# A change to a kernel

A Trainium2 kernel in raw Bass. Each change is traced through the code before it is run; then its result is given, and at the end why.

## The inputs

From the reference program:

~~~python
D_MODEL = 1024
BATCH = 1
SEQ = 256
DEPTH = 2
MLSTM_HEADS = 4
MLSTM_QK_DIM = 128
MLSTM_V_DIM = 256
MLSTM_CHUNK = 64
CONV_K = 4
SB_HEADS = 16
SB_HEAD_DIM = D_MODEL // SB_HEADS
Q_BLOCK = 128
N_EXPERTS = 64
TOP_K = 8
N_GROUPS = 8
TOPK_GROUPS = 4
EXPERT_FF = 128
SHARED_FF = 256
ROUTED_SCALE = 2.5
EPS = 1e-6
MLSTM_QK = MLSTM_HEADS * MLSTM_QK_DIM
MLSTM_V = MLSTM_HEADS * MLSTM_V_DIM
SB_WIDTH = SB_HEADS * SB_HEAD_DIM
IN_WIDTH = 2 * MLSTM_QK + 2 * MLSTM_V + 2 * MLSTM_HEADS + 3 * SB_WIDTH + 2 * D_MODEL
kernel_name = 'hybrid_mlstm_stickbreak_moe'
_drawn_inputs = setup_inputs
def setup_inputs(seed: int = 0) -> dict:
    key = jax.random.key(seed)
    ks = jax.random.split(key, 24)
    nrm = lambda k, shape, sc: jax.random.normal(k, shape, jnp.float32) * sc
    E, F, FS = N_EXPERTS, EXPERT_FF, SHARED_FF
    return {
        'x': nrm(ks[0], (BATCH, SEQ, D_MODEL), 1.0),
        'c': nrm(ks[1], (BATCH, D_MODEL), 1.0),
        'ada_w': nrm(ks[2], (DEPTH, D_MODEL, 6 * D_MODEL), 0.5 * D_MODEL ** -0.5),
        'ada_b': nrm(ks[3], (DEPTH, 6 * D_MODEL), 0.02),
        'norm1_w': 1.0 + nrm(ks[4], (DEPTH, D_MODEL), 0.05),
        'w_in': nrm(ks[5], (DEPTH, D_MODEL, IN_WIDTH), D_MODEL ** -0.5),
        'conv_w': nrm(ks[6], (DEPTH, CONV_K, 2 * MLSTM_QK), CONV_K ** -0.5),
        'conv_b': nrm(ks[7], (DEPTH, 2 * MLSTM_QK), 0.02),
        'm_igate_b': nrm(ks[8], (DEPTH, MLSTM_HEADS), 0.1),
        'm_fgate_b': 3.0 + nrm(ks[9], (DEPTH, MLSTM_HEADS), 0.5),
        'm_norm_w': 1.0 + nrm(ks[10], (DEPTH, MLSTM_V), 0.05),
        'w_proj_a': nrm(ks[11], (DEPTH, MLSTM_V, D_MODEL), MLSTM_V ** -0.5),
        'w_proj_b': nrm(ks[12], (DEPTH, SB_WIDTH, D_MODEL), SB_WIDTH ** -0.5),
        'w_out': nrm(ks[13], (DEPTH, D_MODEL, D_MODEL), D_MODEL ** -0.5),
        'norm2_w': 1.0 + nrm(ks[14], (DEPTH, D_MODEL), 0.05),
        'router_w': nrm(ks[15], (DEPTH, D_MODEL, E), D_MODEL ** -0.5),
        'router_b': nrm(ks[16], (DEPTH, E), 0.01),
        'w_gate': nrm(ks[17], (DEPTH, E, D_MODEL, F), D_MODEL ** -0.5),
        'w_up': nrm(ks[18], (DEPTH, E, D_MODEL, F), D_MODEL ** -0.5),
        'w_down': nrm(ks[19], (DEPTH, E, F, D_MODEL), F ** -0.5),
        'sh_gate': nrm(ks[20], (DEPTH, D_MODEL, FS), D_MODEL ** -0.5),
        'sh_up': nrm(ks[21], (DEPTH, D_MODEL, FS), D_MODEL ** -0.5),
        'sh_down': nrm(ks[22], (DEPTH, FS, D_MODEL), FS ** -0.5),
        'final_norm_w': 1.0 + nrm(ks[23], (D_MODEL,), 0.05),
    }
def setup_inputs(seed=0):
    import zlib
    import numpy as np
    out = dict(_drawn_inputs(seed))
    spreads = {}
    factors = {'conv_b': 4.56, 'm_igate_b': 64.0}
    for name, (base, spread) in spreads.items():
        noise = np.random.default_rng([zlib.crc32(name.encode()), seed]).standard_normal(out[name].shape)
        drawn = base * np.exp(spread * noise) if base else spread * noise
        out[name] = __import__('jax').numpy.asarray(drawn.astype(out[name].dtype))
    for name, factor in factors.items():
        out[name] = (out[name] * factor).astype(out[name].dtype)
    return out
~~~

## The kernel

This version passes the check below. Parts that the changes do not touch are left out, as marked.

~~~python
from contextlib import ExitStack
import concourse.bass as bass
from concourse import mybir
F32 = mybir.dt.float32
F32R = mybir.dt.float32r
ALU = mybir.AluOpType
ACT = mybir.ActivationFunctionType
AX = mybir.AxisListType
P = 128
EPS = 1e-6
ROUTED_SCALE = 2.5
TOP_K, TOPK_GROUPS, N_GROUPS = 8, 4, 8
RING = 4
AHEAD = RING - 1
MASKED = -1e30
# ... lines 16 to 23 stand in the diff
def hold(eng, sem):
    eng.sem_inc(sem, 1)
class Steps:
    def __init__(self, eng, sem, per_layer):
        self.eng, self.sem, self.per_layer = eng, sem, per_layer
        self.base, self.k = 0, 0
    def at(self, base):
        self.base, self.k = base, 0
    def count(self, ins):
        self.k += 1
        ins.then_inc(self.sem, 1)
    def wait_for(self, k):
        self.eng.wait_ge(self.sem, self.base + k)
    def link(self, ins):
        self.count(ins)
        self.wait_for(self.k)
def trunk(nc, x, c, ada_w, ada_b, norm1_w, w_in, conv_w, conv_b, m_igate_b, m_fgate_b, m_norm_w,
          w_proj_a, w_proj_b, w_out, norm2_w, router_w, router_b, w_gate, w_up, w_down,
          sh_gate, sh_up, sh_down, final_norm_w, gates_dram, out):
    _, T, D = x.shape
    L = ada_w.shape[0]
    TB, KB = T // P, D // P
    E, FF = w_gate.shape[1], w_gate.shape[3]
    H = m_igate_b.shape[1]
    QK = conv_w.shape[2] // (2 * H)
    V = w_proj_a.shape[1] // H
# ... lines 50 to 57 left out
    PAIRS_IT, SB_U = 4, 16
# ... lines 59 to 61 left out
    EXP_IT = 4
# ... lines 63 to 70 left out
    with ExitStack() as ctx:
        def sb(name, shape, dt=F32):
            return ctx.enter_context(nc.sbuf_tensor(name, shape, dt))
        def sem(name):
            return ctx.enter_context(nc.semaphore(name))
        PS = ctx.enter_context(nc.psum_tensor("PS", [P, 8, 512], F32))
# ... lines 77 to 80 left out
        ada_acc = sb("ada_acc", [P, 2 * D])
        x_sb = sb("x_sb", [P, TB, D])
        h_hi = sb("h_hi", [P, KB, T], F32R)
        h_lo = sb("h_lo", [P, KB, T], F32R)
        hm_hi = sb("hm_hi", [P, KB, T], F32R)
        hm_lo = sb("hm_lo", [P, KB, T], F32R)
        hs_hi = sb("hs_hi", [P, KB, T], F32R)
# ... lines 88 to 98 stand in the diff
        sp_hi = sb("sp_hi", [P, 2, CAUSAL], F32R)
        sp_lo = sb("sp_lo", [P, 2, CAUSAL], F32R)
# ... lines 101 to 114 left out
        sig = sb("sig", [P, 2, T])
# ... lines 116 to 118 left out
        gate_b = M_sb
        ident = sb("ident", [P, P])
# ... lines 121 to 125 left out
        zeros_r = sb("zeros_r", [P, P], F32R)
        head_sel = sb("head_sel", [H, H, P])
        cond = sb("cond", [P, KB])
        c_sb = sb("c_sb", [P, 2, KB])
# ... lines 130 to 134 left out
        ab = sb("ab", [P, 2, 2, KB])
# ... lines 136 to 138 left out
        st = sb("st", [P, 8, 2])
# ... lines 140 to 142 left out
        rep = sb("rep", [P, TB, E])
        gts = sb("gts", [P, TB, E])
        m8 = sb("m8", [P, TB, N_GROUPS, 8])
        gp = sb("gp", [P, TB, 16])
        gr = sb("gr", [P, TB, 16])
# ... lines 148 to 154 stand in the diff
        r_i, r_f, r_b, r_m, r_t, r_e = rows
        w_s0, w_s1 = M_sb, att[:].rearrange("p a b -> p (a b)")[:, 0:H * P].rearrange("p (h t) -> p h t", h=H)
        S_f, S_hi, S_lo = sp[:, 0, :], sp_hi[:, 0, :], sp_lo[:, 0, :]
        hmn = zt[:, :, 0:V]
# ... lines 159 to 165 left out
        c_loaded = sem("c_loaded")
# ... lines 167 to 170 left out
        ada_zero = sem("ada_zero")
        ada0_loaded = [sem(f"ada0_loaded{i}") for i in range(3)]
        ada0_used = sem("ada0_used")
        adan_loaded = sem("adan_loaded")
        adan_used = sem("adan_used")
# ... lines 176 to 184 stand in the diff
        par_ready = sem("par_ready")
        acc_ready = sem("acc_ready")
        ada_red = sem("ada_red")
        ab_ready = sem("ab_ready")
        row_a = sem("row_a")
        row_v = sem("row_v")
# ... lines 191 to 235 left out
        bank_done = sem("bank_done")
        mix_added = sem("mix_added")
        rt_ready = sem("rt_ready")
        sc_turned = sem("sc_turned")
# ... lines 240 to 245 stand in the diff
        hid_full = sem("hid_full")
        hidhi_ready = sem("hidhi_ready")
        hid_ready = sem("hid_ready")
        out_ready = sem("out_ready")
        stored = sem("stored")
        dve_step = sem("dve_step")
        pool_held, pe_held, dve_held = sem("pool_held"), sem("pe_held"), sem("dve_held")
        EV = E + 2
        ND = STEPS
# ... lines 255 to 264 stand in the diff
                sp_e.dma_start(raw[:, i % RING, 0:width].rearrange("p (k n) -> p k n", n=src.shape[-1]),
                               src).then_inc(raw_loaded[i % RING], 16)
            def cols(w, l, col, n=P, k0=0, nk=KB):
                v = w[ds(l), :, ds(col, n)].rearrange("o (p k) n -> (o p) k n", k=KB)
# ... lines 269 to 272 left out
            for k in range(KB):
                if k >= 3:
                    sp_e.wait_ge(ada0_used, k - 2)
                sp_e.dma_start(ada0_raw[k % 3], ada_w[0:1, :, 0:2 * D].rearrange("o (p k) n -> (o p) k n", k=KB)[:, k, :]
                               ).then_inc(ada0_loaded[k % 3], 16)
            with sp_e.Fori(0, L) as l:
                g = l * GL
                load(cols(w_in, l, MI, 2 * H), g, 0, 2 * H * KB)
                with sp_e.Fori(0, NPAIR // PAIRS_IT) as it:
                    gi = g + g_sb + it * (SB_U // RING)
                    col = it * (PAIRS_IT * P)
# ... lines 284 to 321 left out
                with sp_e.Fori(0, E // EXP_IT - 1) as it:
                    for n in range(EXP_IT):
                        expert_units(it * EXP_IT + (n + 1), g + g_moe + it * 3, 3 * (n + 1),
                                     expert_out(l, it * EXP_IT + n))
                for n in range(EXP_IT - 1):
                    e = E - EXP_IT + 1 + n
                    expert_units(e, g + g_moe + (E // EXP_IT - 1) * 3, 3 * (n + 1), expert_out(l, e - 1))
                load(cols(sh_gate, l, P), g + g_post, 0)
# ... lines 330 to 342 stand in the diff
                ins.then_inc(consts, 1)
                pool.wait_ge(consts, ks[0])
            step(nc.gpsimd.memset(ones[:], 1.0))
            step(nc.gpsimd.memset(ident[:], 0.0))
            step(nc.gpsimd.affine_select(out=ident[:], in_=ident[:], compare_op=ALU.not_equal, fill=1.0,
                                         base=0, pattern=[[-1, P]], channel_multiplier=1))
# ... lines 349 to 352 left out
            step(nc.gpsimd.affine_select(out=f, in_=f, compare_op=ALU.is_gt, fill=MASKED,
                                         base=0, pattern=[[1, P]], channel_multiplier=-1))
# ... lines 355 to 357 left out
            step(nc.gpsimd.affine_select(out=f, in_=f, compare_op=ALU.is_ge, fill=0.0,
                                         base=0, pattern=[[-1, P]], channel_multiplier=1))
            step(nc.gpsimd.tensor_copy(negtri[:], f))
            step(nc.gpsimd.memset(head_sel[:], 0.0))
            step(nc.gpsimd.affine_select(out=head_sel[:], in_=head_sel[:], compare_op=ALU.not_equal, fill=1.0,
                                         base=0, pattern=[[-1, H], [0, P]], channel_multiplier=1))
# ... lines 364 to 366 left out
            def conditioning(l, part):
                pool.wait_ge(ada_red, l * 3 + part)
                hold(pool, pool_held)
                nc.gpsimd.memset(ada_acc[:], 0.0).then_inc(ada_zero, 1)
                pool.wait_ge(ada_zero, l * 3 + part)
                hold(pool, pool_held)
                with pool.Fori(0, KB // 2) as it:
# ... lines 374 to 386 left out
                    for j in range(2):
                        pool.wait_ge(ada_scaled, l * 16 + n * 2 + (j + 1))
                        pool.wait_ge(ada_summed, n * 2 + (j + 2))
                        hold(pool, pool_held)
                        nc.gpsimd.tensor_tensor(ada_acc[:], ada_acc[:], ada_raw[:, j, :], ALU.add).then_inc(ada_summed, 1)
                pool.wait_ge(ada_summed, l * 16 + (8 * part + 2))
# ... lines 393 to 400 stand in the diff
                load_small(par_rows[0:NT * KB, :], conv_w[ds(l)].rearrange("o t (b p) -> (o t b) p", p=P))
                load_small(par_rows[NT * KB:NT * KB + KB, :], conv_b[ds(l), :].rearrange("o (b p) -> (o b) p", p=P))
# ... lines 403 to 409 left out
                load_small(gbias[:, 1:2], m_fgate_b[ds(l), :].rearrange("o h -> h o"))
# ... lines 411 to 416 stand in the diff
                    nc.gpsimd.memset(w.bitcast(F32), 0.0).then_inc(q_zeroed, 1)
                pool.dma_start(g2_sb[:], ada_b[ds(l), 5 * D:6 * D].to_broadcast([P, D])).then_inc(g2_loaded, 16)
                conditioning(l, 1)
                pool.wait_ge(w_ready, l * (2 * H) + 2 * H)
                hold(pool, pool_held)
                for w in (w_s0[:, :, 0:P], w_s1):
# ... lines 423 to 446 stand in the diff
                        nl = nc.s_assert_within(l + 1, 0, L - 1,
                                                skip_runtime_bounds_check_because="l < L - 1 in this branch")
                        pool.dma_start(ada_raw[:, 0, 0:D],
                                       ada_w[ds(nl), :, ds(half * D, D)].rearrange(
                                           "o (p k) n -> (o p) k n", k=KB)[:, ds(k), :]).then_inc(adan_loaded, 16)
                        pool.wait_ge(adan_loaded, (l * 16 + it + 1) * 16)
                        hold(pool, pool_held)
                        nc.gpsimd.tensor_tensor(ada_raw[:, 0, 0:D], ada_raw[:, 0, 0:D],
                                                cond[:, ds(k)].to_broadcast([P, D]), ALU.mult).then_inc(ada_scaled, 1)
                        pool.wait_ge(ada_scaled, l * 32 + it + 17)
# ... lines 457 to 462 stand in the diff
        @block.scalar
        def _(act):
            act.wait_ge(c_loaded, 16)
            nc.scalar.activation(c_sb[:, 1, :], c_sb[:, 0, :], ACT.Sigmoid).then_inc(sig_ready, 1)
            def split(g, i, width=1024):
                act.wait_ge(unit_used, g * RING + i + 1)
                act.wait_ge(raw_loaded[i % RING], (g + i // RING + 1) * 16)
                nc.scalar.activation(w_hi[:, i % RING, 0:width], raw[:, i % RING, 0:width], ACT.Copy
                                     ).then_inc(hi_ready, 1)
            def used(g, i):
                act.wait_ge(unit_used, g * RING + (i + 1 + RING))
            def norm_in(order, whole):
# ... lines 475 to 494 stand in the diff
                nc.scalar.activation(r_t, r_t, ACT.Exp, scale=-1.0).then_inc(row_a, 1)
                act.wait_ge(row_a, l * 3 + 1)
                nc.scalar.activation(r_t, r_t, ACT.Ln, bias=1.0).then_inc(row_a, 1)
                act.wait_ge(row_v, l * 3 + 4)
                nc.scalar.activation(r_e, r_e, ACT.Exp, scale=-1.0).then_inc(row_a, 1)
                with act.Fori(0, NPAIR // PAIRS_IT) as it:
                    gi = g + g_sb + it * (SB_U // RING)
                    pr = l * NPAIR + it * PAIRS_IT
                    def att_part(n):
# ... lines 504 to 506 left out
                        nc.scalar.activation(att_hi[:], att[:], ACT.Copy).then_inc(atthi_ready, 1)
                    def av_part(n, jj):
                        act.wait_ge(av_done, n + 1)
                        for a in range(2):
                            q = slice(a * DH, (a + 1) * DH)
                            nc.scalar.activation(hs_hi[q, ds(jj), :],
                                                 PS[q, 3:4, a * T:(a + 1) * T], ACT.Copy).then_inc(hshi_ready, 1)
                    def ga_part(i, jj, bank=2):
                        split(gi, i + AHEAD)
                        used(gi, i)
                        nc.scalar.activation(ga_sb[:, ds(jj), :], PS[:, bank:bank + 1, 0:T], ACT.Copy).then_inc(g_evac, 1)
# ... lines 518 to 554 left out
                for h in range(H):
                    nc.scalar.activation(w_s1[:, h, :], M_sb[:, h, P:T], ACT.Exp, bias=ucol[:, 1, h:h + 1],
                                         scale=-1.0).then_inc(w_ready, 1)
                act.wait_ge(w_ready, l * (2 * H) + H)
                for h in range(H):
                    nc.scalar.activation(w_s0[:, h, :], M_sb[:, h, :], ACT.Exp, bias=ucol[:, 0, h:h + 1],
                                         scale=-1.0).then_inc(w_ready, 1)
                with act.Fori(0, H) as it:
# ... lines 563 to 587 left out
                    for t in range(TB):
                        nc.scalar.activation(hmn[:, t, :], PS[:, 4 + t, 0:V], ACT.Square, scale=st[:, 2, t:t + 1],
                                             accum_out=st[:, 3, t:t + 1]).then_inc(sq_ready, 1)
                    split(gi, 8 + AHEAD)
                    used(gi, 8)
                    nc.scalar.activation(gb_sb[:, ds(it * 2, 2), :], PS[:, 7, :].rearrange("p (a t) -> p a t", t=T),
                                         ACT.Copy).then_inc(g_evac, 1)
                    act.wait_ge(hmf_ready, n + 1)
                    nc.scalar.activation(hm_hi[:, ds(it * 2, 2), :], conv[:], ACT.Copy).then_inc(hmhi_ready, 1)
                with act.Fori(0, KB // 2) as it:
                    gi = g + g_pj + it * (PJ_U // RING)
                    for b in range(2):
# ... lines 600 to 608 left out
                        nc.scalar.activation(h_hi[:, ds(it * 2 + b), :], y1.rearrange("p (a t) -> p a t", a=1),
                                             ACT.Copy).then_inc(yhi_ready, 1)
                for i in range(8):
# ... lines 612 to 618 stand in the diff
                split(g + g_out, 10 + AHEAD)
                def hidden(n, par, gi, i):
                    used(gi, i)
                    nc.scalar.activation(sig[:, par, :], PS[:, 6 + par, 0:T], ACT.Silu).then_inc(silu_ready, 1)
                    act.wait_ge(hid_full, n + 4)
# ... lines 624 to 629 stand in the diff
                        split(gi, 3 * e + AHEAD)
                        split(gi, 3 * e + 1 + AHEAD)
                        hidden(l * EV + it * EXP_IT + (e + 1), e % 2, gi, 3 * e + 1)
# ... lines 633 to 637 left out
        def _(dve):
            steps = Steps(dve, dve_step, ND)
            link = steps.link
            v = nc.vector
            dve.sem_inc(lo_ready, RING)
            dve.sem_inc(s_ready, 1)
            dve.sem_inc(yf_ready, 2)
# ... lines 645 to 657 stand in the diff
                v.scalar_tensor_tensor(ada_acc[:], ada0_raw[k % 3], cond[:, k:k + 1], ada_acc[:], ALU.mult, ALU.add
                                       ).then_inc(ada0_used, 1)
                dve.wait_ge(ada0_used, k + 1)
            dve.sem_inc(adan_used, 1)
            def split(g, i, width=1024):
                dve.wait_ge(hi_ready, g * RING + i + 1)
                s = i % RING
                v.tensor_tensor(w_lo[:, s, 0:width], raw[:, s, 0:width], w_hi[:, s, 0:width].bitcast(F32),
# ... lines 666 to 691 stand in the diff
                        kk = 2 * b + k
                        ins = v.tensor_scalar(h_full[:, b % 2, k * T:(k + 1) * T], PS[:, b, k * T:(k + 1) * T],
                                              ab[:, which, 0, kk:kk + 1], ab[:, which, 1, kk:kk + 1],
                                              ALU.mult, ALU.add)
                    ins.then_inc(hf_ready, 1)
                def low(b):
# ... lines 698 to 725 stand in the diff
                link(v.tensor_scalar(r_f, PS[0:H, 4, T:2 * T], gbias[:, 1:2], None, ALU.add))
                link(v.tensor_scalar(r_b, r_f, -1.0, None, ALU.mult))
                v.tensor_tensor(r_t, r_f, r_b, ALU.max).then_inc(row_v, 1)
# ... lines 729 to 734 left out
                v.tensor_tensor(r_e, r_b, r_f, ALU.add).then_inc(row_v, 1)
# ... lines 736 to 738 left out
                ins.then_inc(row_v, 1)
                n_head = steps.k
                with dve.Fori(0, NPAIR // PAIRS_IT) as it:
                    gi = g + g_sb + it * (SB_U // RING)
                    pr = l * NPAIR + it * PAIRS_IT
                    def att_part(n):
                        dve.wait_ge(atthi_ready, n + 1)
                        v.tensor_tensor(att_lo[:], att[:], att_hi[:].bitcast(F32), ALU.subtract).then_inc(attlo_ready, 1)
# ... lines 747 to 798 left out
                with dve.Fori(0, H) as it:
# ... lines 800 to 809 left out
                    for j in range(NT):
                        for a in range(2):
# ... lines 812 to 814 left out
                            else:
                                steps.wait_for(base_conv + 2 * j - 1 + a)
# ... lines 817 to 826 left out
                    v.tensor_tensor(conv[:, 1, :], conv[:, 1, :], sig[:, 1, :], ALU.mult).then_inc(qkf_ready, 1)
                    dve.wait_ge(qkhi_ready, l * (NPAIR + H) + it + (NPAIR + 1))
                    v.tensor_tensor(qk_lo[:], conv[:], qk_hi[:].bitcast(F32), ALU.subtract).then_inc(qk_ready, 1)
                    dve.wait_ge(vhi_ready, l * NVAL + it + (NPAIR // 2 + 1))
# ... lines 831 to 837 stand in the diff
                                    ALU.mult)
                    v.tensor_tensor(S_f[:, T:CAUSAL], PS[:, 3, T:CAUSAL],
# ... lines 840 to 847 stand in the diff
                    link(v.tensor_scalar(st[:, 4, :], den, -1.0, None, ALU.mult))
# ... lines 849 to 858 stand in the diff
                    split(gi, 8 + AHEAD)
# ... lines 860 to 867 left out
                    v.tensor_tensor(hm_lo[:, ds(it * 2, 2), :], conv[:], hm_hi[:, ds(it * 2, 2), :].bitcast(F32),
                                    ALU.subtract).then_inc(hm_ready, 1)
# ... lines 870 to 872 left out
                dve.wait_ge(ada_red, l * 3 + 3)
# ... lines 874 to 961 left out
                def hidden(n, par, gate):
# ... lines 963 to 967 left out
                    ins.then_inc(hid_full, 1)
                    dve.wait_ge(hidhi_ready, n + 1)
                    v.tensor_tensor(hid_lo[:, par, :], conv[:, par, :], hid_hi[:, par, :].bitcast(F32),
                                    ALU.subtract).then_inc(hid_ready, 1)
                hidden(l * EV, 1, None)
                dve.wait_ge(gt_done, l * 1 + 1)
                v.tensor_copy(gT, PS[0:E, 4, 0:T]).then_inc(gT_ready, 1)
                n_moe = n_pj + steps.k
                with dve.Fori(0, E // EXP_IT) as it:
                    gi = g + g_moe + it * 3
                    steps.at(l * ND + n_moe + it * EXP_IT)
# ... lines 979 to 1013 stand in the diff
            pe.sem_inc(unit_used, RING)
            pe.wait_ge(consts, N_CONST)
            def three(out, a, b, start, stop, check=False):
# ... lines 1017 to 1024 stand in the diff
                pe.wait_ge(lo_ready, g * RING + (i + 1 + RING))
# ... lines 1026 to 1033 left out
            def token_major(g, i, q):
                w = unit(g, i, V, 4)
                for t in range(TB):
                    for k in range(4):
                        kk = 4 * q + k
                        ins = three(PS[:, 1, t * V:(t + 1) * V],
                                    (h_hi[:, kk, t * P:(t + 1) * P], h_lo[:, kk, t * P:(t + 1) * P]),
                                    (w[0][:, k, :], w[1][:, k, :]), kk == 0 and t == 0, kk == KB - 1)
# ... lines 1042 to 1052 stand in the diff
                for k in range(KB):
                    ins = mm(PS[:, bank, out_col + k:out_col + k + 1], ada_acc[:, off + k:off + D:KB], ones[:, 0:1],
                             start=True, stop=True, skip_group_check=True)
# ... lines 1056 to 1061 left out
            with pe.Fori(0, L) as l:
# ... lines 1063 to 1066 left out
                nc.tensor.transpose(PS[:, 6, 0:NROW], par_rows[:], ident[0:NROW, 0:NROW]).then_inc(par_t, 1)
                pe.wait_ge(acc_ready, l * 3 + 1)
                ones_cols(0, 0, 7)
                ones_cols(D, KB, 7).then_inc(ada_red, 1)
# ... lines 1071 to 1079 left out
                with pe.Fori(0, NPAIR // PAIRS_IT) as it:
# ... lines 1081 to 1092 left out
                    def sums(n, j):
                        pe.wait_ge(splo_ready, n + 1)
                        o0, o1 = PS[:, 4 + 2 * (j % 2), :], PS[:, 5 + 2 * (j % 2), :]
                        for w in (spf_hi, spf_lo):
# ... lines 1097 to 1099 left out
                            ins = mm(o1[:, 0:T], negtri[:], w[:, 2 * T:2 * CAUSAL], start=False, stop=w is spf_lo,
                                     skip_group_check=True)
# ... lines 1102 to 1140 left out
                with pe.Fori(0, H) as it:
# ... lines 1142 to 1159 left out
                    for t in range(TB):
                        for s in range(t + 1):
                            col = t * P if s == 0 else T
# ... lines 1163 to 1185 left out
                for i in range(8):
# ... lines 1187 to 1189 left out
                    for t in range(TB):
                        bank = (6 if i < 4 else 0) + t
                        for k in range(2):
                            kk = 2 * q + k
# ... lines 1194 to 1209 left out
                def down(g, i, n, par, stop=False):
                    w = unit(g, i, 512, 2)
                    pe.wait_ge(hid_ready, n + 1)
                    for t in range(TB):
                        for h in range(2):
# ... lines 1215 to 1217 left out
                            if stop and 2 * t + h < 3:
                                ins.then_inc(bank_done, 1)
# ... lines 1220 to 1223 left out
                hold(pe, pe_held)
                for t in range(TB):
                    ins = nc.tensor.transpose(PS[:, 5, t * E:(t + 1) * E], scT[:, t * P:(t + 1) * P], ident[0:E, 0:E])
# ... lines 1227 to 1240 stand in the diff
                        down(gi, 3 * e + 2, l * EV + it * EXP_IT + e, 1 - e % 2)
                        hidden(gi, 3 * e + 3, 1 - e % 2)
                down(g + g_post, 2, l * EV + E, 1)
                down(g + g_post, 3, l * EV + (E + 1), 0, True)
# ... lines 1245 to 1259 left out
    gates = nc.dram_tensor("gates_dram", (experts, tokens), _mybir.dt.float32, kind="Internal").ap()
# ... lines 1261 to 1264 left out
~~~

## The check

Each version is built for the chip and then run in the instruction-level simulator with its race detector on. The run must end, and the outputs must be finite and agree with the reference within bounds. A version can fail by a data race, a semaphore race, a deadlock, NaN or inf, wrong values, a read of memory that it has not written, or a refusal by the build. The simulator fills memory that was never written with NaN and refuses most reads of bytes that still belong to an earlier tile. The race detector takes semaphore waits and drains, with what follows from them, as order. Queue order serves between TensorE's matmuls and transposes, except in the row-tile case below; on another engine it does not order a compute instruction's write after an earlier compute instruction's read, whatever the distance. It also counts as data races, when nothing orders them, two engines on one PSUM bank and 32-partition quadrant, reads included; two matmuls from different row tiles of one tiling mode into one bank and quadrant; and two Pool instructions in which different Q7 cores both read or both write the same 16 partitions, the cores being counted from each operand's start partition. A wait on an engine's compute instruction covers its earlier compute instructions. Most reads of SBUF or PSUM bytes last written under another tensor's name are refused, padding included.

## Change 1, to the kernel above

~~~diff
--- before.py
+++ after.py
@@ -16,8 +16,8 @@
 FAR = 3e38
 N_SMALL = 11
 N_CONST = 17
-N_HEAD = 22
-STEPS = 230
+N_HEAD = 25
+STEPS = 248
 LEXP = "natural_log_exp_and_others"
 def ds(i, n=1):
     return bass.ds(i, n)
@@ -88,11 +88,12 @@
         hs_lo = sb("hs_lo", [P, KB, T], F32R)
         ga_sb = sb("ga_sb", [P, KB, T])
         gb_sb = sb("gb_sb", [P, KB, T])
-        squares = ga_sb[:].rearrange("p a b -> p (a b)").rearrange("p (t d) -> p t d", t=TB)
+        xn = ga_sb[:].rearrange("p a b -> p (a b)").rearrange("p (t d) -> p t d", t=TB)
         g1_sb = sb("g1_sb", [P, D])
         g2_sb = sb("g2_sb", [P, D])
         ada0_raw = [ada_raw[:, 0, :], ada_raw[:, 1, :], gb_sb[:].rearrange("p a b -> p (a b)")]
         h_full = gb_sb[:, 0:4, :].rearrange("p (a b) t -> p a (b t)", a=2)
+        h_part = gb_sb[:].rearrange("p (a b) t -> p a (b t)", b=2)
         qz_hi, qz_lo = hm_hi[:, 0:2, :], hm_lo[:, 0:2, :]
         zt = sb("zt", [P, 2, CAUSAL])
         sp = sb("sp", [P, 2, CAUSAL])
@@ -148,7 +149,6 @@
         t8 = sb("t8", [P, TB, 8])
         gm = sb("gm", [P, 2, TB, N_GROUPS])
         gT, scT = mo_sb[0:E, 0, :], mo_sb[0:E, 1, :]
-        diag = sig[:, :, 0:P]
         row_keep = [conv[0:H, 0, :], conv[0:H, 1, :], mo_sb[0:H, 1, :]]
         rows = [sp[0:H, 0, 0:T], att[0:H, 0, 0:T], sp[0:H, 1, 0:T], att[0:H, 1, 0:T],
                 zt[0:H, 0, 0:T], zt[0:H, 1, 0:T]]
@@ -176,9 +176,10 @@
         g2_loaded = sem("g2_loaded")
         consts = sem("consts")
         ss_done = sem("ss_done")
-        diag_ready = sem("diag_ready")
+        xn_ready = sem("xn_ready")
         tr_done = sem("tr_done")
         hf_ready = sem("hf_ready")
+        hfa_ready = sem("hfa_ready")
         hhi_ready = sem("hhi_ready")
         h_ready = sem("h_ready")
         par_t = sem("par_t")
@@ -240,6 +241,8 @@
         gts_ready = sem("gts_ready")
         gt_done = sem("gt_done")
         gT_ready = sem("gT_ready")
+        gb_done = sem("gb_done")
+        gate_ready = sem("gate_ready")
         gT_stored = sem("gT_stored")
         gate_loaded = [sem("gate_loaded0"), sem("gate_loaded1")]
         silu_ready = sem("silu_ready")
@@ -255,10 +258,13 @@
         block = ctx.enter_context(nc.Block())
         BY_ROWS = [(0, 0), (0, 1), (1, 0), (1, 1)]
         BY_HALVES = [(0, 0), (1, 0), (0, 1), (1, 1)]
+        def two(w):
+            return w.rearrange("p (a t) -> p a t", a=2)
         def scores_bank(par):
             return PS[:, 4 + 2 * par:6 + 2 * par, :].rearrange("p a b -> p (a b)")[:, 0:2 * CAUSAL]
         @block.sync
         def _(sp_e):
+            sp_e.dma_start(c_sb[:, 0, :], c.rearrange("o (p k) -> (o p) k", k=KB)).then_inc(c_loaded, 16)
             sp_e.dma_start(x_sb[:], x.rearrange("o (t p) d -> p (o t) d", p=P)).then_inc(x_loaded, 16)
             def load(src, g, i, width=1024):
                 sp_e.wait_ge(lo_ready, g * RING + i + 1)
@@ -330,13 +336,13 @@
                 load(cols(sh_up, l, P), g + g_post, 1)
                 load(expert_out(l, E - 1), g + g_post, 2)
                 load(shared_out(l, 1), g + g_post, 3)
-            sp_e.wait_ge(out_ready, 1)
-            sp_e.dma_start(out.rearrange("o (t p) d -> p (o t) d", p=P), x_sb[:]).then_inc(stored, 16)
-            sp_e.wait_ge(stored, 16)
+            for t in range(TB):
+                sp_e.wait_ge(out_ready, t + 1)
+                sp_e.dma_start(out[0, t * P:(t + 1) * P, :], x_sb[:, t, :]).then_inc(stored, 16)
+            sp_e.wait_ge(stored, TB * 16)
         @block.gpsimd
         def _(pool):
             pool.sem_inc(ada_summed, 2)
-            pool.dma_start(c_sb[:, 0, :], c.rearrange("o (p k) -> (o p) k", k=KB)).then_inc(c_loaded, 16)
             ks = [0]
             def step(ins):
                 ks[0] += 1
@@ -393,8 +399,6 @@
                 pool.sem_inc(acc_ready, 1)
             assert ks[0] == N_CONST, ks[0]
             with pool.Fori(0, L) as l:
-                pool.wait_ge(adan_used, l * 16 + 1)
-                pool.sem_inc(acc_ready, 1)
                 small = []
                 def load_small(dst, src):
                     small.append(pool.dma_start(dst, src).then_inc(par_loaded, 16))
@@ -411,6 +415,8 @@
                 load_small(g1_sb[:], ada_b[ds(l), 2 * D:3 * D].to_broadcast([P, D]))
                 load_small(rb[:], router_b[ds(l), :].to_broadcast([P, E]))
                 assert len(small) == N_SMALL
+                pool.wait_ge(adan_used, l * 16 + 1)
+                pool.sem_inc(acc_ready, 1)
                 pool.wait_ge(mix_added, l * 8 + 4)
                 hold(pool, pool_held)
                 for w in (qz_hi, qz_lo):
@@ -423,24 +429,20 @@
                     nc.gpsimd.affine_select(out=w, in_=w, compare_op=ALU.is_ge, fill=0.0, base=0,
                                             pattern=[[0, H], [1, P]], channel_multiplier=-1).then_inc(w_masked, 1)
                 conditioning(l, 2)
+                pool.wait_ge(ada_red, l * 3 + 3)
+                hold(pool, pool_held)
+                nc.gpsimd.memset(ada_acc[:], 0.0).then_inc(ada_zero, 1)
+                pool.wait_ge(ada_zero, l * 3 + 3)
+                hold(pool, pool_held)
                 pool.wait_ge(gT_ready, l * 1 + 1)
                 hold(pool, pool_held)
                 pool.dma_start(gates_dram, gT).then_inc(gT_stored, 16)
                 pool.wait_ge(gT_stored, l * 16 + 16)
                 hold(pool, pool_held)
-                pool.wait_ge(ada_red, l * 3 + 3)
-                hold(pool, pool_held)
-                nc.gpsimd.memset(ada_acc[:], 0.0).then_inc(ada_zero, 1)
-                pool.wait_ge(ada_zero, l * 3 + 3)
-                hold(pool, pool_held)
+                for e in (2, 3):
+                    pool.dma_start(gate_b[:, e, :], gates_dram[e:e + 1, :].to_broadcast([P, T])).then_inc(gate_loaded[1], 16)
                 with pool.Fori(0, 2) as half, pool.Fori(0, KB) as k:
                     it = half * KB + k
-                    for s in range(2):
-                        pool.wait_ge(hid_full, l * EV + it * EXP_IT + (2 * s + 2))
-                        hold(pool, pool_held)
-                        src = gates_dram[ds(it * EXP_IT + 2 * s, 2), :].rearrange("(o e) t -> o (e t)", o=1).to_broadcast([P, 2 * T])
-                        pool.dma_start(gate_b[:, 2 * s:2 * s + 2, :].rearrange("p e t -> p (e t)"), src
-                                       ).then_inc(gate_loaded[s], 16)
                     with pool.If_lt(pool.to_reg(l), L - 1):
                         pool.wait_ge(adan_used, l * 16 + it + 1)
                         hold(pool, pool_held)
@@ -457,6 +459,17 @@
                         hold(pool, pool_held)
                         nc.gpsimd.tensor_tensor(ada_acc[:, ds(half * D, D)], ada_acc[:, ds(half * D, D)],
                                                 ada_raw[:, 0, 0:D], ALU.add).then_inc(adan_used, 1)
+                    with pool.If_lt(pool.to_reg(it), E // EXP_IT - 1):
+                        nx = nc.s_assert_within(it + 1, 0, E // EXP_IT - 1,
+                                                skip_runtime_bounds_check_because="it is below the last in this branch")
+                        for e in range(EXP_IT):
+                            if e == 2:
+                                pool.wait_ge(gate_loaded[0], (l * (E // EXP_IT - 1) + it + 1) * 32)
+                                pool.sem_inc(gate_ready, 1)
+                            pool.wait_ge(hid_full, l * EV + it * EXP_IT + (e + 5))
+                            hold(pool, pool_held)
+                            pool.dma_start(gate_b[:, e, :], gates_dram[ds(nx * EXP_IT + e), :].to_broadcast([P, T])
+                                           ).then_inc(gate_loaded[e // 2], 16)
             pool.wait_ge(mix_added, L * 8 + 4)
             pool.dma_start(g1_sb[:], final_norm_w.rearrange("(o d) -> o d", o=1).to_broadcast([P, D])
                            ).then_inc(par_loaded, 16)
@@ -475,20 +488,36 @@
                 for t, h in order:
                     act.wait_ge(mix_added, whole)
                     whole = whole + 1
-                    nc.scalar.activation(squares[:, t, h * 512:(h + 1) * 512], x_sb[:, t, h * 512:(h + 1) * 512],
+                    nc.scalar.activation(xn[:, t, h * 512:(h + 1) * 512], x_sb[:, t, h * 512:(h + 1) * 512],
                                          ACT.Square, accum_out=st[:, h, t:t + 1]).then_inc(ss_done, 1)
-            def norm_hi(n):
-                for b in range(4):
-                    act.wait_ge(hf_ready, n * 4 + (b + 1))
+            def norm_hi(n, which):
+                def full(b):
+                    if b:
+                        act.wait_ge(h_ready, n * 4 + (b - 1))
+                    act.wait_ge(tr_done, n * 4 + b + 1)
+                    for k in range(2):
+                        kk = 2 * b + k
+                        ins = nc.scalar.activation(h_full[:, b % 2, k * T:(k + 1) * T], PS[:, b, k * T:(k + 1) * T],
+                                                   ACT.Identity, scale=ab[:, which, 0, kk:kk + 1],
+                                                   bias=ab[:, which, 1, kk:kk + 1])
+                    ins.then_inc(hfa_ready, 1)
+                    act.wait_ge(hfa_ready, n * 2 + (b // 2 + 1))
+                def high(b):
                     nc.scalar.activation(h_hi[:, 2 * b:2 * b + 2, :], h_full[:, b % 2, :].rearrange(
                         "p (k t) -> p k t", t=T), ACT.Copy).then_inc(hhi_ready, 1)
+                act.wait_ge(ab_ready, n + 1)
+                for b in (0, 2):
+                    full(b)
+                    high(b)
+                    act.wait_ge(hf_ready, n * 2 + (b // 2 + 1))
+                    high(b + 1)
             with act.Fori(0, L) as l:
                 g = l * GL
+                norm_in(BY_ROWS, l * 8 + 1)
                 split(g, 0, 2 * H * KB)
                 split(g, 1)
                 split(g, 2)
-                norm_in(BY_ROWS, l * 8 + 1)
-                norm_hi(l * 2)
+                norm_hi(l * 2, 0)
                 split(g, 3)
                 nc.scalar.preload_act_table_set(LEXP)
                 act.wait_ge(row_v, l * 3 + 3)
@@ -612,7 +641,7 @@
                     split(g + g_out, i + 1 + AHEAD, E * KB if i + 1 + AHEAD == 9 else 1024)
                 norm_in(BY_HALVES, l * 8 + 5)
                 split(g + g_out, 9 + AHEAD)
-                norm_hi(l * 2 + 1)
+                norm_hi(l * 2 + 1, 1)
                 used(g + g_out, 9)
                 nc.scalar.activation(scT, PS[0:E, 4, 0:T], ACT.Sigmoid
                                      ).then_inc(rt_ready, 1)
@@ -624,6 +653,8 @@
                     nc.scalar.activation(hid_hi[:, par, :], conv[:, par, :], ACT.Copy).then_inc(hidhi_ready, 1)
                 split(g + g_out, 11 + AHEAD)
                 hidden(l * EV, 1, g + g_out, 11)
+                act.wait_ge(gb_done, l * 1 + 1)
+                nc.scalar.activation(gate_b[:, 0:2, :], two(PS[:, 5, :]), ACT.Copy).then_inc(gate_ready, 1)
                 with act.Fori(0, E // EXP_IT) as it:
                     gi = g + g_moe + it * 3
                     for e in range(EXP_IT):
@@ -645,13 +676,11 @@
             dve.sem_inc(hm_ready, 1)
             dve.sem_inc(y_ready, 1)
             dve.sem_inc(hid_full, 3)
-            dve.wait_ge(consts, N_CONST)
+            v.memset(ada_acc[:], 0.0).then_inc(row_v, 1)
             dve.wait_ge(x_loaded, 16)
             dve.sem_inc(mix_added, 4)
             dve.wait_ge(sig_ready, 1)
             v.tensor_tensor(cond[:], c_sb[:, 0, :], c_sb[:, 1, :], ALU.mult).then_inc(row_v, 1)
-            dve.wait_ge(row_v, 1)
-            v.memset(ada_acc[:], 0.0).then_inc(row_v, 1)
             dve.wait_ge(row_v, 2)
             for k in range(KB):
                 dve.wait_ge(ada0_loaded[k % 3], (k // 3 + 1) * 16)
@@ -666,26 +695,32 @@
                                 ALU.subtract).then_inc(lo_ready, 1)
             def used(g, i):
                 dve.wait_ge(unit_used, g * RING + (i + 1 + RING))
-            def rsqrt(a, y, t):
-                link(v.tensor_scalar(y.bitcast(mybir.dt.int32), a.bitcast(mybir.dt.int32), -0.5, 1597463007.0,
-                                     ALU.mult, ALU.add))
+            def rsqrt(b, y, t):
+                link(v.tensor_scalar(y.bitcast(mybir.dt.int32), b.bitcast(mybir.dt.int32), -0.5,
+                                     1597463007.0 - 2.0 ** 22 - 2.0 ** 31, ALU.mult, ALU.add))
+                col = [slice(0, 1), slice(1, 2)]
                 for i in range(3):
-                    link(v.scalar_tensor_tensor(t, y, -0.5, y, ALU.mult, ALU.mult))
-                    link(v.tensor_tensor(t, t, a, ALU.mult))
-                    link(v.scalar_tensor_tensor(a if i == 2 else y, t, 1.5, y, ALU.add, ALU.mult))
+                    for c in col:
+                        if i:
+                            steps.wait_for(steps.k - 1)
+                        steps.count(v.scalar_tensor_tensor(t[:, c], y[:, c], b[:, c], y[:, c], ALU.mult, ALU.mult))
+                    for c in col:
+                        steps.wait_for(steps.k - 1)
+                        steps.count(v.scalar_tensor_tensor(y[:, c], t[:, c], 1.5, y[:, c], ALU.subtract, ALU.mult))
+                steps.wait_for(steps.k)
             def rstd(n):
                 dve.wait_ge(ss_done, n * 4 + 4)
                 link(v.tensor_tensor(st[:, 1, :], st[:, 0, :], st[:, 1, :], ALU.add))
-                link(v.tensor_scalar(st[:, 1, :], st[:, 1, :], 1.0 / D, EPS, ALU.mult, ALU.add))
+                link(v.tensor_scalar(st[:, 1, :], st[:, 1, :], 0.5 / D, 0.5 * EPS, ALU.mult, ALU.add))
                 rsqrt(st[:, 1, :], st[:, 7, :], st[:, 6, :])
             def norm(n):
                 rstd(n)
                 for t in range(TB):
-                    v.tensor_scalar(diag[:, t, :], ident[:], st[:, 1, t:t + 1], None, ALU.mult
-                                    ).then_inc(diag_ready, 1)
+                    v.tensor_scalar(xn[:, t, :], x_sb[:, t, :], st[:, 7, t:t + 1], None, ALU.mult
+                                    ).then_inc(xn_ready, 1)
             def modulated(n, which):
                 def full(b):
-                    if b >= 2:
+                    if b == 3:
                         dve.wait_ge(h_ready, n * 4 + (b - 1))
                     dve.wait_ge(tr_done, n * 4 + b + 1)
                     for k in range(2):
@@ -698,28 +733,28 @@
                     dve.wait_ge(hhi_ready, n * 4 + b + 1)
                     v.tensor_tensor(h_lo[:, 2 * b:2 * b + 2, :], h_full[:, b % 2, :].rearrange("p (k t) -> p k t", t=T),
                                     h_hi[:, 2 * b:2 * b + 2, :].bitcast(F32), ALU.subtract).then_inc(h_ready, 1)
-                full(0)
-                for b in range(1, 4):
+                for b in (1, 3):
                     full(b)
                     low(b - 1)
-                low(3)
+                    low(b)
             def factor(which, cols):
                 link(v.tensor_tensor(ab[:, which, 0, :], cols, bcol[:, 2 * which + 1, :], ALU.add))
                 link(v.scalar_tensor_tensor(ab[:, which, 0, :], ab[:, which, 0, :], 1.0, nw[:, which, :],
                                             ALU.add, ALU.mult))
+                dve.sem_inc(ab_ready, 1)
             with dve.Fori(0, L) as l:
                 g = l * GL
                 steps.at(l * ND)
+                norm(l * 2)
                 split(g, 0, 2 * H * KB)
                 split(g, 1)
-                split(g, 2)
-                norm(l * 2)
                 dve.wait_ge(par_t, l * 1 + 1)
                 link(v.tensor_copy(par[:], PS[:, 6, 0:NROW]))
                 dve.wait_ge(ada_red, l * 3 + 1)
                 link(v.tensor_tensor(ab[:, 0, 1, :], PS[:, 7, 0:KB], bcol[:, 0, :], ALU.add))
                 factor(0, PS[:, 7, KB:2 * KB])
                 modulated(l * 2, 0)
+                split(g, 2)
                 split(g, 3)
                 used(g, 0)
                 link(v.tensor_scalar(r_i, PS[0:H, 4, 0:T], gbias[:, 0:1], None, ALU.add))
@@ -831,7 +866,6 @@
                     v.tensor_tensor(v_lo[:, :, 0:V], PS[:, 1, :].rearrange("p (a v) -> p a v", v=V),
                                     v_hi[:, :, 0:V].bitcast(F32), ALU.subtract).then_inc(v_ready, 1)
                     split(gi, 4 + AHEAD)
-                    split(gi, 5 + AHEAD)
                     dve.wait_ge(s_done, n + 1)
                     dve.wait_ge(w_masked, l * 2 + 2)
                     v.tensor_tensor(S_f[:, 0:T], PS[:, 3, 0:T], w_s0[:, ds(it), :].rearrange("p a t -> p (a t)"),
@@ -840,8 +874,8 @@
                                     w_s1[:, ds(it), :].rearrange("p a t -> p (a t)"), ALU.mult).then_inc(sf_ready, 1)
                     dve.wait_ge(shi_ready, n + 1)
                     v.tensor_tensor(S_lo, S_f, S_hi.bitcast(F32), ALU.subtract).then_inc(s_ready, 1)
+                    split(gi, 5 + AHEAD)
                     split(gi, 6 + AHEAD)
-                    split(gi, 7 + AHEAD)
                     dve.wait_ge(num_done, n + 1)
                     den = PS[:, 4:6, V:V + 1].rearrange("p a b -> p (a b)")
                     em = emcol[:, :, ds(it)].rearrange("p a b -> p (a b)")
@@ -849,10 +883,11 @@
                     link(v.tensor_tensor(st[:, 4, :], st[:, 4, :], den, ALU.max))
                     link(v.tensor_tensor(st[:, 4, :], st[:, 4, :], em, ALU.max))
                     v.reciprocal(st[:, 2, :], st[:, 4, :]).then_inc(r_ready, 1)
+                    split(gi, 7 + AHEAD)
                     dve.wait_ge(sq_ready, n * 2 + 2)
-                    link(v.tensor_scalar(st[:, 5, :], st[:, 3, :], 1.0 / V, EPS, ALU.mult, ALU.add))
+                    link(v.tensor_scalar(st[:, 5, :], st[:, 3, :], 0.5 / V, 0.5 * EPS, ALU.mult, ALU.add))
                     rsqrt(st[:, 5, :], st[:, 7, :], st[:, 6, :])
-                    link(v.tensor_tensor(st[:, 6, :], st[:, 5, :], st[:, 2, :], ALU.mult))
+                    link(v.tensor_tensor(st[:, 6, :], st[:, 7, :], st[:, 2, :], ALU.mult))
                     for t in range(TB):
                         v.tensor_scalar(hmn[:, t, :], PS[:, 4 + t, 0:V], st[:, 6, t:t + 1], None, ALU.mult
                                         ).then_inc(hmn_ready, 1)
@@ -979,35 +1014,39 @@
                     for e in range(EXP_IT):
                         split(gi, 3 * e + AHEAD)
                         split(gi, 3 * e + 1 + AHEAD)
-                        if e % 2 == 0:
-                            dve.wait_ge(gate_loaded[e // 2], (l * (E // EXP_IT) + it + 1) * 16)
+                        if e == 0:
+                            dve.wait_ge(gate_ready, l * (E // EXP_IT) + it + 1)
+                        elif e == 2:
+                            dve.wait_ge(gate_loaded[1], (l * (E // EXP_IT) + it + 1) * 32)
                         hidden(l * EV + it * EXP_IT + (e + 1), e % 2, e)
                         split(gi, 3 * e + 2 + AHEAD)
                 n_post = n_moe + E
                 steps.at(l * ND + n_post)
                 split(g + g_post, AHEAD)
                 hidden(l * EV + (E + 1), 0, None)
-                for t in range(TB):
-                    for h in range(2):
-                        if 2 * t + h < 3:
-                            dve.wait_ge(bank_done, l * 5 + (2 * t + h + 3))
+                base = steps.k
+                for i in range(5):
+                    if i < 4:
+                        if i < 3:
+                            dve.wait_ge(bank_done, l * 5 + (i + 3))
                         else:
                             used(g + g_post, 3)
-                        link(v.tensor_tensor(h_full[:, h, :], PS[:, 2 * t + h, :], g2_sb[:, h * 512:(h + 1) * 512],
-                                             ALU.mult))
-                        ins = v.tensor_tensor(x_sb[:, t, h * 512:(h + 1) * 512], x_sb[:, t, h * 512:(h + 1) * 512],
-                                              h_full[:, h, :], ALU.add)
-                        ins.then_inc(mix_added, 1)
-                        dve.wait_ge(mix_added, l * 8 + (9 + 2 * t + h))
+                        steps.count(v.tensor_tensor(h_part[:, i, :], PS[:, i, :], g2_sb[:, i % 2 * 512:(i % 2 + 1) * 512],
+                                                    ALU.mult))
+                    if i:
+                        steps.wait_for(base + i)
+                        t, h = (i - 1) // 2, (i - 1) % 2
+                        v.tensor_tensor(x_sb[:, t, h * 512:(h + 1) * 512], x_sb[:, t, h * 512:(h + 1) * 512],
+                                        h_part[:, i - 1, :], ALU.add).then_inc(mix_added, 1)
+                dve.wait_ge(mix_added, l * 8 + 12)
                 total = n_post + steps.k
                 assert total == ND, total
             steps.at(L * ND)
             rstd(L * 2)
             dve.wait_ge(par_loaded, (L * N_SMALL + 1) * 16)
             for t in range(TB):
-                ins = v.scalar_tensor_tensor(x_sb[:, t, :], x_sb[:, t, :], st[:, 1, t:t + 1], g1_sb[:],
-                                             ALU.mult, ALU.mult)
-            ins.then_inc(out_ready, 1)
+                v.scalar_tensor_tensor(x_sb[:, t, :], x_sb[:, t, :], st[:, 7, t:t + 1], g1_sb[:],
+                                       ALU.mult, ALU.mult).then_inc(out_ready, 1)
         @block.tensor
         def _(pe):
             mm = nc.tensor.matmul
@@ -1017,8 +1056,6 @@
                 mm(out, a[0], b[0], start=start, stop=False, skip_group_check=True)
                 mm(out, a[0], b[1], start=False, stop=False, skip_group_check=True)
                 return mm(out, a[1], b[0], start=False, stop=stop, skip_group_check=True)
-            def two(w):
-                return w.rearrange("p (a t) -> p a t", a=2)
             def twice(w):
                 return w.to_broadcast([w.shape[0], 2, w.shape[2]])
             def unit(g, i, n, nk=KB):
@@ -1042,11 +1079,10 @@
                 ins.then_inc(unit_used, 1)
             def turn(n):
                 for t in range(TB):
-                    pe.wait_ge(diag_ready, n * 2 + (t + 1))
+                    pe.wait_ge(xn_ready, n * 2 + (t + 1))
                     for k in range(KB):
                         col = (k % 2) * T + t * P
-                        ins = mm(PS[:, k // 2, col:col + P], x_sb[:, t, k:D:KB], diag[:, t, :], start=True, stop=True,
-                                 skip_group_check=True)
+                        ins = nc.tensor.transpose(PS[:, k // 2, col:col + P], xn[:, t, k:D:KB], ident[:])
                         if t == 1 and k % 2:
                             ins.then_inc(tr_done, 1)
             def ones_cols(off, out_col, bank):
@@ -1227,14 +1263,19 @@
                 ins.then_inc(sc_turned, 1)
                 feat_major(g + g_out, 11, PS[:, 7, T:2 * T])
                 hidden(g + g_moe, 0, 0)
-                for b in range(4):
-                    mm(PS[:, b, :], zeros_r[:], h_hi[:, 0:2, :].rearrange("p a b -> p (a b)"), start=True, stop=False,
-                       skip_group_check=True)
                 pe.wait_ge(gts_ready, l * 1 + 1)
                 hold(pe, pe_held)
                 for t in range(TB):
                     ins = nc.tensor.transpose(PS[0:E, 4, t * P:(t + 1) * P], gts[:, t, :], ident[:])
                 ins.then_inc(gt_done, 1)
+                for b in range(4):
+                    mm(PS[:, b, :], zeros_r[:], h_hi[:, 0:2, :].rearrange("p a b -> p (a b)"), start=True, stop=False,
+                       skip_group_check=True)
+                pe.wait_ge(gT_ready, l * 1 + 1)
+                for e in range(2):
+                    ins = mm(PS[:, 5, e * T:(e + 1) * T], head_sel[:, e, :], gT[0:H, :], start=True, stop=True,
+                             skip_group_check=True)
+                ins.then_inc(gb_done, 1)
                 with pe.Fori(0, E // EXP_IT) as it:
                     gi = g + g_moe + it * 3
                     for e in range(EXP_IT):
~~~

### Trace

1. Hunks, in order.
   - N_HEAD goes 22→25 and STEPS 230→248.
   - `squares` becomes `xn` (ga_sb); `h_part` views gb_sb; `diag` goes. New semaphores: xn_ready, hfa_ready, gb_done, gate_ready.
   - The `c` load moves to sync. The output store splits in two.
   - Pool: acc_ready, ada_acc memset and gate loads are reordered.
   - ACT: `norm_in` moves first, `norm_hi` evacuates banks 0 and 2, and gate_b[:,0:2] is copied from bank 5.
   - DVE: the consts wait goes; `rsqrt`, `norm`, `modulated`, split order, gate waits and the final add change.
   - PE: transposes of xn, two broadcast matmuls into bank 5, zeros moved.

2. Step counts. The old rsqrt links 1+9=10; the new one counts 1+12=13, so +3. A layer holds norm twice and four heads: 6·3=18, and 230+18=248. One head gains 3: 22+3=25. The final add had four links and has four counts. The constants agree.

3. rsqrt arithmetic. b=a/2, so bits(b)=bits(a)−2^23, and −0.5·bits(b)−2^22 equals −0.5·bits(a). The −2^31 sets the sign bit: for b=0.5 the sum is about −1.083e9, inside int32, and y is about −1/√a. Each round gives t=b·y² and y=(t−1.5)·y, which flips the sign: −, +, −, +. After three rounds y is positive. Result row 7 is what `norm`, the head (`st[:, 7, :]`) and the final scaling now read.

4. rsqrt order. With k0 linked: t0=k0+1, t1=k0+2; y0 waits k0+1, y1 waits k0+2; the second t0 waits k0+3, its y0 producer. The last `wait_for(steps.k)` covers both columns. Is row 7's reader in `norm` safe from a later write? DVE waits tr_done, which PE raises after xn_ready. Closed.

5. xn. ACT's squares land in ga_sb, and DVE overwrites after `ss_done, n * 4 + 4`, all four. PE waits xn_ready n·2+t+1. Transposing `xn[:, t, k:D:KB]` puts feature p·KB+k on partition p, the old layout. fp32 in, fp32 out, identity 128×128. Later ga_sb writes by ACT follow `used`, whose unit comes after the transposes on PE. Closed.

6. modulated handshake, n=0. ACT waits ab_ready 1 and tr_done 1, fills slot 0, waits hfa 1, hhi=1. DVE waits tr_done 2, fills slot 1, hf=1; low(0) waits hhi 1, h_ready=1. ACT waits hf 1, high(1), hhi=2; full(2) waits h_ready 1, so slot 0's readers are finished. DVE low(1), h_ready=2; full(3) waits it; ACT waits hf 2, high(3); low(2) and low(3) follow. With n=3 the targets are 12+…, 6+… and ab_ready 4, one `factor` call per norm. No cycle. ACT and DVE read different banks of 0–3, and tr_done fires per bank. Identity with [P,1] scale and bias is legal on ScalarE. The `factor(1, …)` call and any other use of ab_ready are in lines left out.

7. Start-up. `row_v` still reaches 2 before `dve.wait_ge(row_v, 2)`, covering memset and cond. c_sb reaches DVE through c_loaded and sig_ready. Does removing the consts wait expose a constant? DVE's printed use of ident is gone, and everything after tr_done follows PE's `consts, N_CONST`. The scratch `f` on Pool is bound in lines left out, so an overlap with early DVE or ACT writes cannot be read off.

8. Early splits. ACT does 0, 1, 2 before norm_hi; DVE does 0, 1, then modulated, then 2, 3. Raw slots 0–3 need only old lo_ready, so nothing waits on modulated in a circle. In the head, before S the DVE has split index 7; 8 and 9 follow S_lo, 10 follows the reciprocal. PE's order there is left out. Loads up to index 11 need only splits up to 7, so the sync queue cannot close a cycle.

9. Pool at layer start. Loads now precede the wait on adan_used l·16+1. Pool itself already waited hid_full up to l·EV+64 in iteration 14 of the former layer, past the small rows' printed readers; g2 still waits mix_added l·8+4. The earlier ada_acc memset keeps `ada_red, l * 3 + 3` before it. Closed.

10. Bank 5 gates. head_sel has ones where p==h, so `head_sel[:, e, :]` with `gT[0:H, :]` yields gate row e on 128 partitions. Bank 5's earlier score read on DVE is finished once gts_ready/gT_ready arrive. Two start=True matmuls fill disjoint halves; as the Trainium skill's PSUM page puts it, the flag clears bits and not data, and nothing accumulates. ACT waits gb_done before copying. Does PE waiting gT_ready hang? DVE needs hidden(l·EV), fed by unit 11 already issued, and gt_done, issued just before. No.

11. gate_ready. ACT adds 1 per layer, Pool 15 (it 0..14): 16, as DVE's l·16+it+1 expects. Could Pool's first increment stand in for ACT's? Pool issues slot 0 only at hid_full l·EV+5; with the initial 3, hidden n brings n+4, so that is loop hidden e=0, which itself waited gate_ready l·16+1. ACT's comes first. Next layer's ACT increment follows DVE's wait for l·16+16.

12. gate_loaded. Index 0: 32 per trip, 15 trips, waited by Pool at (l·15+it+1)·32. Index 1: 32 initial plus 15·32, matching (l·16+it+1)·32; last trip of layer 0 is 512. The skill's DMA page warns about sharing a semaphore between transfers in flight; here each wait is for the complete total of every transfer issued, and slot e=2's next load starts only after that hidden, hence after the wait. Slots are rewritten only after hid_full it·4+e+5, their reader. At it=15 the branch is skipped.

13. Final add. i=0..3 multiply into four disjoint h_part slots; add i−1 waits base+i. Banks wait bank_done l·5+3..5, then used. `mix_added, l * 8 + 12` covers all four adds, so the next layer's ACT write to h_full, after ab_ready, is ordered. The stores wait out_ready 1 and 2, and stored 32.

14. Weighing: no printed line yields a fault. The riskiest new access is the gate_b rewrite with mixed ACT and Pool increments, closed by `pool.wait_ge(hid_full, l * EV + it * EXP_IT + (e + 5))`. Remaining doubt lies in the hidden scratch `f` behind the removed consts wait and in the hidden head order. The forecast is a pass.

Verdict before the run: it passes the check (chance of passing: 77 in 100).

### Result

The version passed the check.

## Why change 1 passed

A near version failed with a data race:

~~~text
PsumBankConflict: PSUM bank conflict (core 0): DVE READ(PS) and the earlier Activation READ(PS) both use PSUM bank 0, partitions 0-31, and nothing orders them: the earlier instruction is Activation instruction #9 and engine DVE is only synchronized with Activation instructions through #7.
Prior Instruction I-1172 : ACT Activation wait:S[tr_done]>=R[Activation_tmp_1169] out=[dt.float32@gb_sb_set+256:[[2048, 128], [1, 256]]] in=[dt.float32@PS_set+256:[[4096, 128], [1, 256]], dt.float32@ab_set+9:[[32, 128], [1, 1]], dt.float32@ab_set+1:[[32, 128], [1, 1]], 0] func=ActivationFunctionType.Identity  update:S[hfa_ready]++1
[cut]
~~~

From that version to this one (the hunks that bear on the fault; 4 others are left out):

~~~diff
--- before.py
+++ after.py
@@ -487,19 +491,25 @@
                     nc.scalar.activation(xn[:, t, h * 512:(h + 1) * 512], x_sb[:, t, h * 512:(h + 1) * 512],
                                          ACT.Square, accum_out=st[:, h, t:t + 1]).then_inc(ss_done, 1)
-            def norm_hi(n, first):
-                act.wait_ge(ab_ready, n + 1)
-                which = 0 if first else 1
-                for b in range(4):
-                    kk = 2 * b + 1
-                    if b >= 2:
+            def norm_hi(n, which):
+                def full(b):
+                    if b:
                         act.wait_ge(h_ready, n * 4 + (b - 1))
                     act.wait_ge(tr_done, n * 4 + b + 1)
-                    nc.scalar.activation(h_full[:, b % 2, T:2 * T], PS[:, b, T:2 * T], ACT.Identity,
-                                         scale=ab[:, which, 0, kk:kk + 1], bias=ab[:, which, 1, kk:kk + 1]
-                                         ).then_inc(hfa_ready, 1)
-                    act.wait_ge(hfa_ready, n * 4 + (b + 1))
-                    act.wait_ge(hf_ready, n * 4 + (b + 1))
+                    for k in range(2):
+                        kk = 2 * b + k
+                        ins = nc.scalar.activation(h_full[:, b % 2, k * T:(k + 1) * T], PS[:, b, k * T:(k + 1) * T],
+                                                   ACT.Identity, scale=ab[:, which, 0, kk:kk + 1],
+                                                   bias=ab[:, which, 1, kk:kk + 1])
+                    ins.then_inc(hfa_ready, 1)
+                    act.wait_ge(hfa_ready, n * 2 + (b // 2 + 1))
+                def high(b):
                     nc.scalar.activation(h_hi[:, 2 * b:2 * b + 2, :], h_full[:, b % 2, :].rearrange(
                         "p (k t) -> p k t", t=T), ACT.Copy).then_inc(hhi_ready, 1)
+                act.wait_ge(ab_ready, n + 1)
+                for b in (0, 2):
+                    full(b)
+                    high(b)
+                    act.wait_ge(hf_ready, n * 2 + (b // 2 + 1))
+                    high(b + 1)
             with act.Fori(0, L) as l:
                 g = l * GL
@@ -508,5 +518,5 @@
                 split(g, 1)
                 split(g, 2)
-                norm_hi(l * 2, True)
+                norm_hi(l * 2, 0)
                 split(g, 3)
                 nc.scalar.preload_act_table_set(LEXP)
@@ -632,5 +642,5 @@
                 norm_in(BY_HALVES, l * 8 + 5)
                 split(g + g_out, 9 + AHEAD)
-                norm_hi(l * 2 + 1, False)
+                norm_hi(l * 2 + 1, 1)
                 used(g + g_out, 9)
                 nc.scalar.activation(scT, PS[0:E, 4, 0:T], ACT.Sigmoid
@@ -711,19 +721,21 @@
             def modulated(n, which):
                 def full(b):
-                    if b >= 2:
+                    if b == 3:
                         dve.wait_ge(h_ready, n * 4 + (b - 1))
                     dve.wait_ge(tr_done, n * 4 + b + 1)
-                    kk = 2 * b
-                    v.tensor_scalar(h_full[:, b % 2, 0:T], PS[:, b, 0:T], ab[:, which, 0, kk:kk + 1],
-                                    ab[:, which, 1, kk:kk + 1], ALU.mult, ALU.add).then_inc(hf_ready, 1)
+                    for k in range(2):
+                        kk = 2 * b + k
+                        ins = v.tensor_scalar(h_full[:, b % 2, k * T:(k + 1) * T], PS[:, b, k * T:(k + 1) * T],
+                                              ab[:, which, 0, kk:kk + 1], ab[:, which, 1, kk:kk + 1],
+                                              ALU.mult, ALU.add)
+                    ins.then_inc(hf_ready, 1)
                 def low(b):
                     dve.wait_ge(hhi_ready, n * 4 + b + 1)
                     v.tensor_tensor(h_lo[:, 2 * b:2 * b + 2, :], h_full[:, b % 2, :].rearrange("p (k t) -> p k t", t=T),
                                     h_hi[:, 2 * b:2 * b + 2, :].bitcast(F32), ALU.subtract).then_inc(h_ready, 1)
-                full(0)
-                for b in range(1, 4):
+                for b in (1, 3):
                     full(b)
                     low(b - 1)
-                low(3)
+                    low(b)
             def factor(which, cols):
                 link(v.tensor_tensor(ab[:, which, 0, :], cols, bcol[:, 2 * which + 1, :], ALU.add))
~~~

The easiest place to break was the evacuation of PSUM banks 0 to 3, now shared by two engines. In the near version both engines took each bank: ACT read `PS[:, b, T:2 * T]` and DVE read `PS[:, b, 0:T]`, each released by the same `tr_done`. No wait put one read before the other. The message names the ACT read at `PS_set+256`, which is the second half of bank 0. The DVE instruction is cut off; it is likely the `b` = 0 read.

The rule comes from the check and the message, and the Trainium skill's PSUM page agrees: two engines on one bank and 32-partition quadrant collide, reads included, even at disjoint columns.

This version splits by bank. ACT runs `for b in (0, 2):` with `full(b)`, and DVE runs `for b in (1, 3):`. ACT raises `hfa_ready` and waits on it before `high(b)`. DVE waits `hf_ready`'s counterpart, `hhi_ready`, in `low(b - 1)` before it goes on. The handshake does not close a cycle: `full(2)` needs `h_ready` 1, which `low(0)` gives without bank 2. In the kernel before the change DVE alone evacuated all four banks, so no pair existed.

On a chip. No chip run of this version is shown, and a pass in the simulator leaves that open.

The trace in hindsight. Step 6 decided it: "ACT and DVE read different banks of 0–3" is the fact whose absence failed the near version, and its handshake counts recount correctly. Step 14 ranked the `gate_b` rewrite as riskiest, while the near run failed at the evacuation. Step 7's doubt about the scratch `f` and the missing consts wait, step 8's PE head order and step 6's left-out `factor(1, …)` rested on unseen lines; the pass settles them for the simulator only.

To carry over. When one evacuation of PSUM is divided between ScalarE and VectorE, check that the division is by bank or quadrant, or that a wait orders the two; disjoint columns of one bank are not enough, even for two reads.
